# A change to a kernel

A Trainium2 kernel in raw Bass. Each change is traced through the code before it is run; then its result is given, and at the end why.

## The inputs

From the reference program:

~~~python
D_MODEL = 1024
BATCH = 1
SEQ = 512
DEPTH = 1
DEC_BATCH = 1
DEC_SEQ = 64
PAST_LEN = 256
CHUNK = 64
HEAD_DIM = 64
A_HEADS = 8
A_KV_HEADS = 2
A_GROUP = A_HEADS // A_KV_HEADS
WINDOW = 128
WIN_CHUNKS = WINDOW // CHUNK
B_HEADS = 8
FOX_BLOCK = 128
ROPE_THETA = 10000.0
ATTN_SCALE = HEAD_DIM ** -0.5
A_Q = A_HEADS * HEAD_DIM
A_KV = A_KV_HEADS * HEAD_DIM
B_W = B_HEADS * HEAD_DIM
IN_COLS = A_Q + 2 * A_KV + 3 * B_W + B_HEADS + 2 * D_MODEL
PEER_HEADS = 8
N_SUBKEYS = 128
N_EXPERTS = N_SUBKEYS * N_SUBKEYS
PEER_TOPK = 16
PEER_KEY_DIM = 256
PEER_HALF = PEER_KEY_DIM // 2
PEER_BLOCK = 128
RMS_EPS = 1e-6
FGATE_BIAS_INIT = 3.0
kernel_name = 'hybrid_swa_fox_peer_stream_step'
_drawn_inputs = setup_inputs
def setup_inputs(seed: int = 0) -> dict:
    key = jax.random.key(seed)
    ks = jax.random.split(key, 20)
    f32 = jnp.float32
    def nrm(k, shape, scale):
        return jax.random.normal(k, shape, f32) * scale
    swa_rows = min(WINDOW, PAST_LEN)
    return {
        'x_prompt': nrm(ks[0], (BATCH, SEQ, D_MODEL), 1.0),
        'x_sample': nrm(ks[1], (DEC_BATCH, DEC_SEQ, D_MODEL), 1.0),
        'cache_swa_k': nrm(ks[2], (DEPTH, DEC_BATCH, swa_rows, A_KV_HEADS, HEAD_DIM), 1.0),
        'cache_swa_v': nrm(ks[3], (DEPTH, DEC_BATCH, swa_rows, A_KV_HEADS, HEAD_DIM), 1.0),
        'cache_fox_k': nrm(ks[4], (DEPTH, DEC_BATCH, PAST_LEN, B_HEADS, HEAD_DIM), 1.0),
        'cache_fox_v': nrm(ks[5], (DEPTH, DEC_BATCH, PAST_LEN, B_HEADS, HEAD_DIM), 1.0),
        'cache_fox_logf': jax.nn.log_sigmoid(FGATE_BIAS_INIT + nrm(ks[6], (DEPTH, DEC_BATCH, PAST_LEN, B_HEADS), 0.5)),
        'g_mix': 1.0 + nrm(ks[7], (DEPTH, D_MODEL), 0.02),
        'w_in': nrm(ks[8], (DEPTH, D_MODEL, IN_COLS), D_MODEL ** -0.5),
        'b_fgate': FGATE_BIAS_INIT + nrm(ks[9], (DEPTH, B_HEADS), 0.1),
        'sinks': nrm(ks[10], (DEPTH, A_HEADS), 0.5),
        'w_a_out': nrm(ks[11], (DEPTH, A_Q, D_MODEL), A_Q ** -0.5),
        'w_b_out': nrm(ks[12], (DEPTH, B_W, D_MODEL), B_W ** -0.5),
        'w_out': nrm(ks[13], (DEPTH, D_MODEL, D_MODEL), D_MODEL ** -0.5),
        'g_ffn': 1.0 + nrm(ks[14], (DEPTH, D_MODEL), 0.02),
        'w_pq': nrm(ks[15], (DEPTH, D_MODEL, PEER_HEADS * PEER_KEY_DIM), D_MODEL ** -0.5),
        'peer_sub_keys': nrm(ks[16], (DEPTH, PEER_HEADS, 2, N_SUBKEYS, PEER_HALF), PEER_HALF ** -0.5),
        'peer_u': nrm(ks[17], (DEPTH, N_EXPERTS, D_MODEL), D_MODEL ** -0.5),
        'peer_v': nrm(ks[18], (DEPTH, N_EXPERTS, D_MODEL), 0.2),
        'g_final': 1.0 + nrm(ks[19], (D_MODEL,), 0.02),
    }
def setup_inputs(seed=0):
    import zlib
    import numpy as np
    out = dict(_drawn_inputs(seed))
    spreads = {}
    factors = {'cache_fox_logf': 44.352, 'g_mix': 2.846, 'sinks': 64.0, 'g_ffn': 11.28, 'g_final': 7.998}
    for name, (base, spread) in spreads.items():
        noise = np.random.default_rng([zlib.crc32(name.encode()), seed]).standard_normal(out[name].shape)
        drawn = base * np.exp(spread * noise) if base else spread * noise
        out[name] = __import__('jax').numpy.asarray(drawn.astype(out[name].dtype))
    for name, factor in factors.items():
        out[name] = (out[name] * factor).astype(out[name].dtype)
    return out
~~~

## The kernel

This version passes the check below. Parts that the changes do not touch are left out, as marked.

~~~python
from contextlib import ExitStack
import numpy as np
import concourse.bass as bass
from concourse import mybir
ALU = mybir.AluOpType
ACT = mybir.ActivationFunctionType
AX_X = mybir.AxisListType.X
F32 = mybir.dt.float32
U32 = mybir.dt.uint32
P = 128
D = 1024
KC = D // P
SEQ, DEC, PAST = 512, 64, 256
HD = 64
HEADS = 8
KV = 2
GRP = HEADS // KV
# ... lines 18 to 23 left out
ROWS = [P, P, P, P, DEC]
# ... lines 25 to 27 left out
NSUB = 128
GROUP = TOPK
RING = 8
UNIT = 2 * GROUP
# ... lines 32 to 47 left out
TILE_ORDER = (0, 1, 4, 2, 3)
NORM_TILES = 3 * TILE_ORDER
PROJ = [("qa", 0), ("qa", 1), ("kv", 0), ("qb", 0), ("qb", 1), ("kb", 0), ("kb", 1), ("vb", 0), ("vb", 1)]
PC = 256
STAGED = ("qa", "kv", "qb", "kb")
STAGES = 4
# ... lines 54 to 60 left out
QUERY = KC * PC + 2 * NSUB
C_IDENT, C_G, C_CAUSAL, C_COS, C_SIN, C_IOTA, C_UPPER, C_END = 0, 128, 144, 272, 432, 592, 608, 736
def part_of(t):
    return next(part for part in PART if t in PART[part])
def column_of(t):
    return P * PART[part_of(t)].index(t)
# ... lines 67 to 87 left out
def turn_of_row(m):
    return sum(slot_of_row(k) == slot_of_row(m) for k in range(m + 1))
COLLECTED = TILE_ORDER
assert list(COLLECTED) == sorted(range(TILES), key=lambda t: gathers_of_tile(t)[-1])
def tick_of_sum(n, i):
# ... lines 93 to 112 stand in the diff
    us = TOKENS[part] * 4 / 2400
    return [(("gate", part, m, w), us * (KC if w < 2 else KC // 2)) for m in range(KC) for w in (b, b + 2)]
def output_items(part):
    out, waiting = [], []
    for q in range(4):
# ... lines 118 to 124 left out
def project_items(part):
# ... lines 126 to 128 left out
    for n, (c, half) in enumerate(PROJ):
        for t in PART[part]:
# ... lines 131 to 135 left out
            last = half == 1 or c == "kv"
            waiting = (c, t) if last and c in STAGED else None
# ... lines 138 to 194 left out
    before = first_front()
# ... lines 196 to 218 left out
        for part in PART:
# ... lines 220 to 270 left out
        _, part, v = item
# ... lines 272 to 284 left out
        _, part, m, w = item
# ... lines 286 to 306 left out
def layer(nc, x_prompt, x_sample, w_proj, w_forget, w_gate, w_z, w_out, w_pq,
# ... lines 308 to 310 left out
    before, slots = plan()
# ... lines 312 to 319 left out
        for job in jobs_of(item):
# ... lines 321 to 347 left out
    with ExitStack() as ctx:
        def sb(name, shape, dt=F32):
            return ctx.enter_context(nc.sbuf_tensor(name, shape, dt))
        def sem(name):
            return ctx.enter_context(nc.semaphore(name))
        qx = sb("qx", [P, 5120])
        qT = {"A": qx[:, 0:1024].rearrange("p (b n) -> p b n", b=8),
# ... lines 355 to 414 left out
        probs, probsT, y_rows = work[:, 0:512], work[:, 512:1024], work[:, 1024:1536]
# ... lines 416 to 419 left out
        ident = const[:, C_IDENT:C_IDENT + P]
        causal = const[:, C_CAUSAL:C_CAUSAL + P]
# ... lines 422 to 426 left out
        one = const[:, C_IOTA + 1:C_IOTA + 2]
        g_row = sb("g_row", [P, D])
        negF = sb("negF", [HEADS, SEQ])
        negF_s = sb("negF_s", [HEADS, PAST + DEC])
        bias_f = sb("bias_f", [P, HEADS])
        sink = sb("sink", [P, HEADS])
        neg_sink = sb("neg_sink", [P, HEADS])
        raw_f = sb("raw_f", [P, TILES, HEADS])
        f_tmp = sb("f_tmp", [P, 6, 2 * HEADS])
        logf = sb("logf", [P, TILES, HEADS])
        cache_f = sb("cache_f", [P, 2, HEADS])
        w_f = sb("w_f", [P, KC, HEADS])
# ... lines 439 to 444 stand in the diff
        inv_first, inv_out = stat[:, 3, 0:1], stat[:, 3, norm_of(0, 1):norm_of(0, 1) + 1]
        spread = sb("spread", [P, 8 * ROW + 24])
        dots_sb = sb("dots_sb", [P, 2, GROUP])
        weights_sb = sb("weights_sb", [P, 2, UNIT])
# ... lines 449 to 475 left out
        rowmax_ready = sem("rowmax_ready")
# ... lines 477 to 489 left out
        u_free = sem("u_free")
        v_free = sem("v_free")
        gelu_ready = sem("gelu_ready")
        weights_ready = sem("weights_ready")
# ... lines 494 to 499 stand in the diff
        gate_spread = sem("gate_spread")
        diag_ready = sem("diag_ready")
        row_summed = sem("row_summed")
        def bank_of(job):
            return bank[jobs[job][0]]
# ... lines 505 to 507 left out
        def used(eng, job):
            b, turn = jobs[job]
            eng.wait_ge(bank_used[b], turn + 1)
        def release(job):
            return bank_used[jobs[job][0]]
# ... lines 513 to 539 left out
        def stores_of_stage(b, upto=None):
            keys = [k for k, n in staged_number.items() if n % STAGES == b and (upto is None or n < upto)]
# ... lines 542 to 544 left out
        def _(sp):
            def load_x(t):
                src = x_prompt[P * t:P * t + P, :] if t < 4 else x_sample
                sp.dma_start(x_of(t)[0:ROWS[t], :], src).then_inc(x_first_loaded[t], 16)
            def load_piece(n):
# ... lines 550 to 552 left out
                src = {"proj": w_proj, "gate": w_gate, "z": w_z, "wout": w_out, "query": w_pq}[kind][i]
                sp.dma_start(piece_ap(by_number[n]), src).then_inc(w_loaded[slot_of[n]], 16)
# ... lines 555 to 557 left out
            def load_half(n, cols, landed):
                sp.dma_start(piece_ap(by_number[n])[:, cols], w_proj[by_number[n][2]][:, cols]).then_inc(landed, 16)
# ... lines 560 to 568 left out
            for dst, src in ((w_f[:], w_forget), (sink[:], sinks.partition_broadcast(P)),
                             (bias_f[:], b_fgate.partition_broadcast(P))):
                sp.dma_start(dst, src).then_inc(small_loaded, 16)
# ... lines 572 to 580 left out
            for dst, src in ((cache_f[:], fox_logf), (kaT_s[:, 0:WINDOW], swa_kT),
                             (kbT_s[:, :, 0:PAST], fox_kT), (cache_va, swa_v), (cache_vb, fox_v)):
                sp.dma_start(dst, src).then_inc(cache_loaded, 16)
            for dst, src in ((s_swa_k, swa_k), (s_swa_v, swa_v)):
                sp.dma_start(dst[0:WINDOW - DEC, :], src[DEC:WINDOW, :]).then_inc(outputs_stored, 16)
            for n, w in enumerate(by_number):
# ... lines 587 to 593 left out
                if w[0] == "wout" and i == 1 and part != "A":
                    used(sp, ("gate", part, KC - 1, 3))
                    for t in PART[part]:
                        if t < 4:
                            sp.dma_start(x_of(t), x_prompt[P * t:P * t + P, :]).then_inc(x_loaded, 16)
                        else:
                            for half in range(2):
                                sp.dma_start(x_of(t)[DEC * half:DEC * half + DEC, :], x_sample).then_inc(x_loaded, 16)
# ... lines 602 to 604 left out
            for n in range(10, 15):
# ... lines 606 to 608 left out
                sp.dma_start(dst, final[t][0:ROWS[t], :]).then_inc(y_stored, 16)
# ... lines 610 to 671 left out
        def _(pe):
# ... lines 673 to 679 left out
            def front(item):
# ... lines 681 to 689 left out
                if kind == "nt":
                    n = item[1]
                    t = NORM_TILES[n]
                    src = x_of(t) if n < 5 else h2_of(t)
# ... lines 694 to 735 left out
                elif kind == "tr":
# ... lines 737 to 747 left out
                    src = stage[:, staged_number[(c, t)] % STAGES, :]
# ... lines 749 to 752 left out
                elif kind == "cumulate":
                    sample = [(P, cache_f[:, 0, :]), (P, cache_f[:, 1, :]), (DEC, logf[0:DEC, 4, :])]
                    prompt = [(P, logf[:, t, :]) for t in range(4)]
                    pe.wait_ge(logf_step, {"A": 5, "B": 10, "C": 15}[item[1]])
                    if item[1] == "B":
                        pe.wait_ge(cache_loaded, 16 * 5)
                    for n in CUMULATED[item[1]]:
                        blocks, first, end = ((prompt, 0, 1), (prompt, 1, 2), (sample, 0, 3), (prompt, 2, 4))[n]
                        ps = take_bank(("cumulate", n))
                        for j in range(first, end):
                            cols = slice(P * (j - first), P * (j - first) + blocks[j][0])
                            for i in range(j + 1):
                                rows = blocks[i][0]
                                sum_of = upper if i == j else one.broadcast_to([P, P])
                                mm = nc.tensor.matmul(ps[0:HEADS, cols], blocks[i][1], sum_of[0:rows, 0:blocks[j][0]],
                                                      start=(i == 0), stop=(i == j))
                        done(mm, ("cumulate", n))
                elif kind == "att":
                    attention(item)
                elif kind == "ytr":
# ... lines 773 to 781 stand in the diff
                    n = TOKENS[part]
                    if m == 0 and w4 >= 2:
                        for t in PART[part]:
                            used(pe, ("ytr", t, ("swa", "fox")[w4 - 2]))
# ... lines 786 to 791 left out
                    else:
                        wv = piece_ap(w).rearrange("p (k n) -> p k n", k=4)[:, :, P * (m % 4):P * (m % 4) + P]
                        for k in range(4):
                            mm = nc.tensor.matmul(ps[:, 0:n], wv[:, k, :], qT[part][:, 4 * (w4 - 2) + k, :],
# ... lines 796 to 828 left out
                elif kind == "wout":
                    _, part, q, t = item
                    pe.wait_ge(mixed_ready, 3 * KC if part == "B" else 4 * KC)
# ... lines 832 to 850 left out
                elif kind == "h":
# ... lines 852 to 860 left out
                    for half in range(2):
                        cols = slice(512 * half, 512 * half + 512)
# ... lines 863 to 874 left out
                elif kind == "even":
# ... lines 876 to 878 left out
                    keys = piece_ap(w)[:, KC * PC:QUERY]
# ... lines 880 to 883 left out
                elif kind == "score":
                    t, h = group_place(item[1])
                    h += t == 4
                    used(pe, query_job(t, h))
                    ps = take_bank(item)
                    keys = piece_ap(w)[:, KC * PC:QUERY]
                    for p2 in range(2):
                        qp_t = qp_of[part_of(t)]
                        first = column_of(t)
                        q = q_odd[:, p2, :] if t == 4 else qp_t[:, h % qp_t.shape[1], p2, first:first + P]
                        mm = nc.tensor.matmul(ps[:, P * p2:P * p2 + P], q, keys[:, P * p2:P * p2 + P],
                                              start=True, stop=True)
                    done(mm, item)
            def attention(item):
                _, part, v = item
# ... lines 899 to 905 stand in the diff
                        pe.wait_ge(cache_loaded, 16 * 5)
                    if v == 0:
                        for pt in PART[part]:
                            for cc in ("qa", "kv"):
                                used(pe, ("tr", cc, pt))
                    if v == len(us) // 2:
                        for pt in PART[part]:
                            for cc in ("qb", "kb"):
                                used(pe, ("tr", cc, pt))
                            if part == "A":
                                used(pe, ("block", "vb"))
                            else:
                                for piece in (7, 8):
                                    used(pe, ("proj", piece, pt))
                        for i in CUMULATED[part]:
# ... lines 921 to 959 stand in the diff
                for r in range(4):
                    out = ps[32 * r:32 * r + 32, 0:UNIT].rearrange("p (i c) -> p i c", c=4)
                    mm = nc.tensor.matmul(out, columns, rows[:, r, :, :], start=True, stop=True)
                return mm
            def expert_sums(n, i):
                t = tile_of_unit(n)
                mine = units_of_tile(t)
                k = COLLECTED.index(t)
# ... lines 968 to 972 left out
                if i == 0:
                    used(pe, ("spread", n))
# ... lines 975 to 978 left out
                for half in range(2):
                    for c in range(4):
                        low = 32 * (c % strips)
# ... lines 982 to 1012 left out
        def _(act):
            def copy_out(job, dst, src, scale=1.0):
                nc.scalar.activation(dst, src, ACT.Copy, scale=scale).then_inc(release(job), 1)
            def front(item):
                kind = item[0]
                if kind == "norm":
# ... lines 1019 to 1021 left out
                    src = x_of(t)[0:r, :]
# ... lines 1023 to 1033 left out
                    nc.scalar.activation(dst, src, ACT.Square, accum_out=stat[0:r, 0, n:n + 1]).then_inc(
# ... lines 1035 to 1038 left out
                elif kind == "nt" and item[1]:
# ... lines 1040 to 1042 left out
                    for half in range(2):
                        job = ("nt", n, half)
                        full(act, job)
                        src = bank_of(job)[:].rearrange("p (b n) -> p b n", b=4)[:, :, 0:ROWS[t]]
# ... lines 1047 to 1068 left out
                elif kind == "block" and item[2][1] == KC and item[1] in ("qb", "kb", "vb"):
# ... lines 1070 to 1072 left out
                    into = vb[:, 0, :] if c == "vb" else stage[:, staged_number[(c, 0)], :]
# ... lines 1074 to 1077 left out
                elif kind == "tr":
# ... lines 1079 to 1092 left out
                    src = bank_of(item)[:].rearrange("p (b n) -> p b n", b=4)[:, :, 0:r]
# ... lines 1094 to 1102 left out
                elif kind == "logf":
                    step, n = {"A": (0, HEADS), "B": (5, 2 * HEADS), "C": (10, 2 * HEADS)}[item[1]]
                    act.wait_ge(logf_step, step + 1)
                    nc.scalar.activation(f_tmp[:, 2, 0:n], f_tmp[:, 1, 0:n], ACT.Exp).then_inc(logf_step, 1)
# ... lines 1107 to 1109 left out
                    if item[1] == "A":
                        act.dma_start(p_logf[0:P, :], logf[:, 0, :]).then_inc(outputs_stored, 16)
                    elif item[1] == "B":
                        act.dma_start(p_logf[P:2 * P, :], logf[:, 1, :]).then_inc(outputs_stored, 16)
                        act.dma_start(s_logf, logf[0:DEC, 4, :]).then_inc(outputs_stored, 16)
# ... lines 1115 to 1117 left out
                elif kind == "att":
                    _, part, v = item
                    us = units(part)
                    if part == "A" and v == 0:
                        nc.scalar.activation(root_tmp[:, 1:2], root_tmp[:, 0:1], ACT.Exp)
# ... lines 1123 to 1140 stand in the diff
                        full(act, job)
# ... lines 1142 to 1165 stand in the diff
                    full(act, item)
                    src = bank_of(item)[:].rearrange("p (b n) -> p b n", b=4)[:, :, 0:ROWS[t]]
                    copy_out(item, qT[part_of(t)][:, first:first + 4, column_of(t):column_of(t) + ROWS[t]], src)
                elif kind == "gate_rows" and item[3][1] == KC:
                    job, q, b = item[:-1], item[1], item[2]
                    full(act, job)
                    copy_out(job, gate_rows[:, b, 512 * q:512 * q + 512], bank_of(job)[:], inv_first)
                elif kind == "sigmoid":
                    b = item[1]
                    used(act, ("gate_rows", 1, b))
# ... lines 1176 to 1186 left out
                elif kind == "gate" and item[3] < 2:
# ... lines 1188 to 1193 left out
                    nc.scalar.activation(gate_sig[:, 0:n], bank_of(item)[:, 0:n], ACT.Sigmoid).then_inc(
# ... lines 1195 to 1208 left out
                elif kind == "score":
# ... lines 1210 to 1213 left out
                    if g in plain and plain.index(g) >= 2:
                        act.wait_ge(selected, plain[plain.index(g) - 2] + 1)
                    copy_out(item, scores_of(g)[first:P, :], bank_of(item)[first:P, 0:2 * NSUB])
                elif kind == "spread":
# ... lines 1218 to 1223 left out
                    for r in range(4):
                        low, high = 32 * r, 32 * r + 32
                        src = bank_of(item)[low:high, 0:UNIT].rearrange("p (i c) -> p i c", c=4)
# ... lines 1227 to 1229 left out
                    ins.then_inc(release(item), 1)
                elif kind == "weights":
                    act.wait_ge(best_ready, item[1] + 1)
                    nc.scalar.activation(best_e[:], best[:], ACT.Exp, bias=small[:, 0:1],
                                         scale=inv_out if group_place(item[1])[0] == 0 else 1.0, accum_out=small[:, 1:2]).then_inc(exp_ready, 1)
# ... lines 1235 to 1242 left out
            def weigh_row(m):
# ... lines 1244 to 1249 left out
                nc.scalar.activation(diag[:, m % DIAGS, :], diag[:, m % DIAGS, :], ACT.Copy, scale=d).then_inc(
# ... lines 1251 to 1274 left out
        def _(dve):
            chain = [0]
            def step(ins):
                chain[0] += 1
                ins.then_inc(vector_chain, 1)
                return chain[0]
            def behind(n):
                dve.wait_ge(vector_chain, n)
            def front(item):
                kind = item[0]
                if kind == "norm":
# ... lines 1286 to 1288 left out
                    src = x_of(t)[0:r, :]
                    dst = src if n < 5 else h2_of(t) if n < 10 else final[t]
                    dve.wait_ge(squares_summed, n + 1)
                    nc.vector.tensor_scalar(stat[0:r, 1, n:n + 1], stat[0:r, 0, n:n + 1], 1.0 / D, EPS,
                                            ALU.mult, ALU.add).then_inc(mean_ready, 1)
# ... lines 1294 to 1305 left out
                elif kind == "turn_out" or item == ("nt", 0):
                    stage_of = int(kind == "turn_out")
                    for job in jobs_of(item):
                        half = job[2]
                        full(dve, job)
                        nc.vector.tensor_tensor(
                            hT["A"][:, 4 * half:4 * half + 4, :], bank_of(job)[:].rearrange("p (b n) -> p b n", b=4),
                            g_col[:, stage_of, 4 * half:4 * half + 4].unsqueeze(2).broadcast_to([P, 4, P]),
                            ALU.mult).then_inc(release(job), 1)
                elif kind == "proj":
                    project(item)
                elif kind == "forget":
                    t = item[1]
                    full(dve, item)
                    into, ps = raw_f[0:ROWS[t], TILE_ORDER.index(t), :], bank_of(item)[0:ROWS[t], 0:HEADS]
                    if t == 0:
                        nc.vector.tensor_scalar(into, ps, inv_first, None, ALU.mult).then_inc(release(item), 1)
                    else:
                        nc.vector.tensor_copy(into, ps).then_inc(release(item), 1)
                elif kind == "logf":
# ... lines 1326 to 1336 left out
                    nc.vector.tensor_scalar(u, e, 1.0, None, ALU.add).then_inc(logf_step, 1)
# ... lines 1338 to 1350 left out
                    else:
                        into = logf[:, 0:1, :] if item[1] == "A" else logf[:, 2:4, :]
                        nc.vector.scalar_tensor_tensor(into.rearrange("p t h -> p (t h)"), z, 0.0, ln,
                                                       ALU.min, ALU.subtract).then_inc(logf_step, 1)
                elif kind == "cumulate":
                    for i in CUMULATED[item[1]]:
                        dst = (negF[:, 0:P], negF[:, P:2 * P], negF_s[:], negF[:, 2 * P:SEQ])[i]
                        job = ("cumulate", i)
                        full(dve, job)
                        nc.vector.tensor_scalar(dst, bank_of(job)[0:HEADS, 0:dst.shape[1]], -1.0, None,
                                                ALU.mult).then_inc(release(job), 1)
                elif kind == "att":
# ... lines 1363 to 1377 stand in the diff
                    n = TOKENS[part]
                    full(dve, item)
                    if m == 0 and w4 == 2:
                        upto = len(STAGED) * (3 if part == "B" else TILES)
# ... lines 1382 to 1384 left out
                    used(dve, ("gate", part, m, w4 - 2))
                    ps = bank_of(item)
                    into = mixed[part][:, m, :]
                    if w4 == 2:
                        if part == "B":
                            nc.vector.tensor_tensor(into[:, n:n + DEC], ps[:, P:n], gate_sig[:, P:n],
                                                    ALU.mult).then_inc(mixed_ready, 1)
                        nc.vector.tensor_tensor(into[:, 0:n], ps[:, 0:n], gate_sig[:, 0:n],
                                                ALU.mult).then_inc(release(item), 1)
                    else:
                        dve.wait_ge(mixed_ready, KC + 2 * m if part == "B" else 3 * KC + m)
                        nc.vector.tensor_tensor(gate_tmp[:, 0:n], ps[:, 0:n], gate_sig[:, 0:n],
                                                ALU.mult).then_inc(release(item), 1)
                        used(dve, item)
                        if part == "B":
                            nc.vector.tensor_tensor(into[:, n:n + DEC], into[:, n:n + DEC], gate_tmp[:, P:n],
                                                    ALU.add).then_inc(mixed_ready, 1)
                        nc.vector.tensor_tensor(into[:, 0:n], into[:, 0:n], gate_tmp[:, 0:n],
                                                ALU.add).then_inc(mixed_ready, 1)
                elif kind == "block" and item[2][1] == KC and item[1] in ("kv", "qa"):
                    project_block(item[1])
                elif kind == "z_mix":
                    _, q, b = item
                    job = ("z_rows", q, b)
                    cols = slice(512 * q, 512 * q + 512)
# ... lines 1410 to 1412 left out
                    if b == 0:
                        nc.vector.tensor_tensor(mixed_rows[:, cols], ps[:], gate_rows[:, 0, cols],
                                                ALU.mult).then_inc(release(job), 1)
                    else:
                        if q:
                            dve.wait_ge(rows_mixed, q)
                        nc.vector.tensor_tensor(gate_wide, ps[:], gate_rows[:, 1, cols], ALU.mult).then_inc(
                            release(job), 1)
                        used(dve, job)
                        nc.vector.tensor_tensor(mixed_rows[:, cols], mixed_rows[:, cols], gate_wide,
                                                ALU.add).then_inc(rows_mixed, 1)
                elif kind == "wout_rows" and item[2][1] == KC:
# ... lines 1425 to 1427 left out
                    cols = slice(512 * q, 512 * q + 512)
                    nc.vector.tensor_tensor(x_of(0)[:, cols], x_again[:, cols], bank_of(job)[:], ALU.add).then_inc(
                        release(job), 1)
                elif kind == "wout":
                    _, part, q, t = item
                    full(dve, item)
                    dve.wait_ge(x_loaded, 16 * {"B": 3, "C": 5}[part])
                    xv = x_of(t)[:, 256 * q:256 * q + 256]
                    nc.vector.tensor_tensor(xv, xv, bank_of(item)[:, 0:256], ALU.add).then_inc(release(item), 1)
                elif kind in ("halves", "sums", "places", "weights"):
                    select(kind, item[1])
                elif kind == "places_t":
# ... lines 1440 to 1443 left out
                    nc.vector.tensor_copy(idx_v[:, n % 2, :], bank_of(item)[:, 0:UNIT]).then_inc(release(item), 1)
# ... lines 1445 to 1456 left out
            def project_block(c):
# ... lines 1458 to 1474 left out
                ins.then_inc(release(job), 1)
# ... lines 1476 to 1483 left out
                lo, hi = (Ellipsis, slice(0, HD // 2)), (Ellipsis, slice(HD // 2, HD))
                nc.vector.tensor_tensor(out[lo], cv[lo], sv[hi], ALU.subtract)
                nc.vector.tensor_tensor(out[hi], cv[hi], sv[lo], ALU.add).then_inc(roped, 1)
            def project(item):
# ... lines 1488 to 1509 left out
                def halves(a):
                    return a[0:r, 0:w].rearrange("p (a b) -> p a b", b=HD // 2)
                nc.vector.tensor_tensor(halves(rope_c), halves(ps), table(cos), ALU.mult)
                nc.vector.tensor_tensor(halves(rope_s), halves(ps), table(sin), ALU.mult).then_inc(release(item), 1)
                used(dve, item)
                cv, sv = (a[0:r, 0:w].rearrange("p (i d) -> p i d", d=HD) for a in (rope_c, rope_s))
                if c == "qa":
                    out = dst.rearrange("p (i k d) -> p i k d", i=GRP, k=KV)[:, :, half, :]
                else:
                    out = dst[:, 0:w].rearrange("p (i d) -> p i d", d=HD)
                lo, hi = slice(0, HD // 2), slice(HD // 2, HD)
                nc.vector.tensor_tensor(out[:, :, lo], cv[:, :, lo], sv[:, :, hi], ALU.subtract)
                nc.vector.tensor_tensor(out[:, :, hi], cv[:, :, hi], sv[:, :, lo], ALU.add).then_inc(roped, 1)
            def attention(item):
                _, part, v = item
                us = units(part)
# ... lines 1526 to 1539 stand in the diff
                            behind(step(nc.vector.memset(ps[0:HD, HD:P], MASKED)))
# ... lines 1541 to 1552 stand in the diff
                step(nc.vector.tensor_scalar(place_u[:, 1, span], place_u[:, 0, span], 4, None, ALU.logical_shift_right))
                behind(step(nc.vector.tensor_scalar(place_u[:, 2, span], place_u[:, 0, span], TOPK - 1, None,
                                                    ALU.bitwise_and)))
                behind(step(nc.vector.tensor_copy(place_f[:, :, span], place_u[:, 1:3, span])))
                hot = onehot[:, 0:n, :]
                for i in range(2):
                    behind(step(nc.vector.tensor_tensor(
                        hot, place_f[:, i, span].unsqueeze(2).broadcast_to([P, n, TOPK]),
                        iota.unsqueeze(1).broadcast_to([P, n, TOPK]), ALU.is_equal)))
                    behind(step(nc.vector.tensor_tensor(
                        hot, hot, top_f[:, i, :].unsqueeze(1).broadcast_to([P, n, TOPK]), ALU.mult)))
                    behind(step(nc.vector.tensor_reduce(picked[:, i, span], hot, AX_X, ALU.add)))
                return nc.vector.scalar_tensor_tensor(
                    experts[:, g % KEPT * GROUP + first:g % KEPT * GROUP + end], picked[:, 0, span], float(NSUB),
                    picked[:, 1, span], ALU.mult, ALU.add)
            def select(part, g):
# ... lines 1569 to 1571 left out
                cols = kept(g)
# ... lines 1573 to 1614 left out
                else:
# ... lines 1616 to 1619 left out
                    nc.vector.tensor_scalar(gates[:, cols], best_e[:], small[:, 2:3], None, ALU.mult).then_inc(
                        selected, 1)
            def dot(i):
# ... lines 1623 to 1625 left out
                if i == gathers_of_tile(t)[0]:
                    dve.wait_ge(h_turned, COLLECTED.index(t) + 1)
                u = u_ring[:, i % RING, :]
                nc.vector.scalar_tensor_tensor(u, u, 1.0, h_psum[:], ALU.mult, ALU.mult,
                                               accum_out=dots_sb[:, g % 2, j:j + 1]).then_inc(u_free, 1)
            def dot_row(m):
# ... lines 1632 to 1635 left out
                if SPLIT + m == gathers_of_tile(t)[0]:
                    dve.wait_ge(h_turned, COLLECTED.index(t) + 1)
                u = uv_ring[:, slot, 0:D]
                nc.vector.scalar_tensor_tensor(u, u, 1.0, h_psum[:], ALU.mult, ALU.mult,
                                               accum_out=dots_sb[:, g % 2, j:j + 1]).then_inc(row_dotted, 1)
# ... lines 1641 to 1664 left out
def constants(g_mix, g_ffn):
# ... lines 1666 to 1668 left out
    row, col = np.arange(P)[:, None], np.arange(P)[None, :]
    c[:, C_CAUSAL:C_CAUSAL + P] = np.where(col <= row, 0.0, MASKED)
    half = HD // 2
# ... lines 1672 to 1680 left out
def kernel(x_prompt, x_sample, cache_swa_k, cache_swa_v, cache_fox_k, cache_fox_v, cache_fox_logf, g_mix, w_in,
# ... lines 1682 to 1691 left out
    keys = np.asarray(peer_sub_keys)[0].transpose(0, 3, 1, 2).reshape(HEADS, P, 2 * NSUB)
# ... lines 1693 to 1722 left out
~~~

## The check

Each version is built for the chip and then run in the instruction-level simulator with its race detector on. The run must end, and the outputs must be finite and agree with the reference within bounds. A version can fail by a data race, a semaphore race, a deadlock, NaN or inf, wrong values, a read of memory that it has not written, or a refusal by the build. The simulator fills memory that was never written with NaN and refuses most reads of bytes that still belong to an earlier tile.

## Change 1, to the kernel above

~~~diff
--- before.py
+++ after.py
@@ -93,20 +93,24 @@
     return n * UNIT + 4 * i + 3 + LEAD
 def branches(part):
     return [(t, br) for br in ("swa", "fox") for t in PART[part]]
+def heads_of_tile(t):
+    return HEADS // 2 if t == 4 else HEADS
+def pair_of_heads(br, p):
+    return (p, p + GRP) if br == "swa" else (2 * p, 2 * p + 1)
 def units(part):
-    return [(t, br, h) for t, br in branches(part) for h in range(HEADS)]
+    return [(t, br, h) for t, br in branches(part) for h in range(heads_of_tile(t))]
 def branch_number(t, br):
     return (branches("A") + branches("B") + branches("C")).index((t, br))
 def unit_number(t, br, h):
-    return branch_number(t, br) * HEADS + h
+    return (units("A") + units("B") + units("C")).index((t, br, h))
 def attention_items(part):
     n = len(units(part))
     out = ([], [], [])
     for v in range(n + 2):
         here = out[0 if v < n // 2 else 1 if v < n // 2 + 2 else 2]
         here.append((("att", part, v), ATTENTION_COST))
-        if v >= 9 and (v - 9) % 8 == 0:
-            t_br = branches(part)[(v - 9) // 8]
+        if v >= 2 and units(part)[v - 2][2] == heads_of_tile(units(part)[v - 2][0]) - 1:
+            t_br = units(part)[v - 2][0:2]
             here += [(("divide",) + t_br, 0.0), (("ytr",) + t_br, 1.0)]
     return out
 def gate_items(part, b):
@@ -439,6 +443,8 @@
         negm = sb("negm", [P, 2, HEADS])
         lsum = sb("lsum", [P, 2, HEADS])
         sink_e = sb("sink_e", [P, 2, HEADS])
+        sink_pair = sb("sink_pair", [P, 2, HEADS // 2])
+        causal_pair = sb("causal_pair", [P, DEC])
         rinv = sb("rinv", [P, HEADS])
         root_tmp = sb("root_tmp", [P, 2])
         stat = sb("stat", [P, 4, 15])
@@ -494,6 +500,8 @@
         spread_cleared = sem("spread_cleared")
         collected = sem("collected")
         h_turned = sem("h_turned")
+        pair_scored = sem("pair_scored")
+        half_turned = sem("half_turned")
         row_landed = [sem(f"row_landed{i}") for i in range(RING)]
         row_dotted = sem("row_dotted")
         row_gelu = sem("row_gelu")
@@ -773,9 +781,19 @@
                     _, t, br = item
                     pe.wait_ge(y_ready, branch_number(t, br) + 1)
                     ps = take_bank(item)
-                    for b in range(4):
-                        mm = nc.tensor.transpose(ps[:, P * b:P * b + ROWS[t]], y_rows[0:ROWS[t], P * b:P * b + P],
-                                                 ident[0:ROWS[t], 0:ROWS[t]])
+                    if t < 4:
+                        for b in range(4):
+                            mm = nc.tensor.transpose(ps[:, P * b:P * b + P], y_rows[:, P * b:P * b + P], ident)
+                    else:
+                        for half in range(2):
+                            for p in range(HEADS // 2):
+                                head = pair_of_heads(br, p)[half]
+                                low, into = slice(DEC * half, DEC * half + DEC), DEC * (head % 2)
+                                mm = nc.tensor.matmul(ps[into:into + HD, P * (head // 2):P * (head // 2) + DEC],
+                                                         y_rows[low, HD * p:HD * p + HD], ident[low, low], start=True, stop=True)
+                            if half == 0:
+                                mm.then_inc(half_turned, 1)
+                                pe.wait_ge(half_turned, 1 + (br == "fox"))
                     done(mm, item)
                 elif kind == "gate":
                     _, part, m, w4 = item
@@ -899,7 +917,7 @@
                 us = units(part)
                 if v < len(us):
                     t, br, h = us[v]
-                    r, c = ROWS[t], column_of(t)
+                    c = column_of(t)
                     kT, first, blocks = key_span(t, br)
                     n = sum(b[0] for b in blocks)
                     if v == 0 and part == "B":
@@ -921,39 +939,53 @@
                             used(pe, ("cumulate", i))
                     job = ("scores", t, br, h)
                     ps = take_bank(job)
-                    if br == "swa":
+                    if t == 4:
+                        for half in range(2):
+                            low = slice(DEC * half, DEC * half + DEC)
+                            head = pair_of_heads(br, h)[half]
+                            q = qT["B"][low, head % GRP if br == "swa" else 4 + h, c:c + DEC]
+                            keys = kT[low, 0:n] if br == "swa" else kT[low, h, 0:n]
+                            mm = nc.tensor.matmul(ps[low, 0:n], q, keys, start=True, stop=(br == "swa"))
+                        if br == "fox":
+                            mm.then_inc(pair_scored, 1)
+                            pe.wait_ge(pair_scored, h + 1)
+                        for half in range(2 if br == "fox" else 0):
+                            head = pair_of_heads(br, h)[half]
+                            mm = nc.tensor.matmul(ps[DEC * half:DEC * half + DEC, 0:n],
+                                                  ident[0:HEADS, head:head + 1].broadcast_to([HEADS, DEC]),
+                                                  negF_s[:, 0:n], start=False, stop=True)
+                    elif br == "swa":
                         lo = HD * (h // GRP)
-                        mm = nc.tensor.matmul(ps[0:r, 0:n], qT[part][lo:lo + HD, h % GRP, c:c + r],
+                        mm = nc.tensor.matmul(ps[:, 0:n], qT[part][lo:lo + HD, h % GRP, c:c + P],
                                               kT[lo:lo + HD, first:first + n], start=True, stop=True)
                     else:
                         lo = HD * (h % 2)
-                        nc.tensor.matmul(ps[0:r, 0:n], qT[part][lo:lo + HD, 4 + h // 2, c:c + r],
+                        nc.tensor.matmul(ps[:, 0:n], qT[part][lo:lo + HD, 4 + h // 2, c:c + P],
                                          kT[lo:lo + HD, h // 2, 0:n], start=True, stop=False)
-                        fs = negF_s if t == 4 else negF
-                        mm = nc.tensor.matmul(ps[0:r, 0:n], ident[0:HEADS, h:h + 1].broadcast_to([HEADS, r]),
-                                              fs[:, 0:n], start=False, stop=True)
+                        mm = nc.tensor.matmul(ps[:, 0:n], ident[0:HEADS, h:h + 1].broadcast_to([HEADS, P]),
+                                              negF[:, 0:n], start=False, stop=True)
                     done(mm, job)
                 if 0 <= v - 1 < len(us):
                     t, br, h = us[v - 1]
-                    r = ROWS[t]
                     job = ("pt", t, br, h)
                     used(pe, ("scores", t, br, h))
                     ps = take_bank(job)
                     for b, (kn, _v) in enumerate(key_span(t, br)[2]):
-                        mm = nc.tensor.transpose(ps[0:kn, P * b:P * b + r], probs[0:r, P * b:P * b + kn],
-                                                 ident[0:r, 0:r])
+                        mm = nc.tensor.transpose(ps[0:kn, P * b:P * b + P], probs[:, P * b:P * b + kn], ident)
                     done(mm, job)
                 if 0 <= v - 2 < len(us):
                     t, br, h = us[v - 2]
-                    r = ROWS[t]
                     job = ("values", t, br, h)
                     used(pe, ("pt", t, br, h))
                     ps = take_bank(job)
                     blocks = key_span(t, br)[2]
-                    col = HD * (h // GRP if br == "swa" else h)
                     for b, (kn, values) in enumerate(blocks):
-                        mm = nc.tensor.matmul(ps[0:r, 0:HD], probsT[0:kn, P * b:P * b + r],
-                                              values[:, col:col + HD], start=(b == 0), stop=(b == len(blocks) - 1))
+                        for half in range(2 if t == 4 else 1):
+                            low = slice(DEC * half, DEC * half + DEC) if t == 4 else slice(0, P)
+                            head = pair_of_heads(br, h)[half] if t == 4 else h
+                            col = HD * (head // GRP if br == "swa" else head)
+                            mm = nc.tensor.matmul(ps[low, 0:HD], probsT[0:kn, P * b + low.start:P * b + low.stop],
+                                                  values[:, col:col + HD], start=(b == 0), stop=(b == len(blocks) - 1))
                     done(mm, job)
             def turn(ps, columns):
                 rows = ident.rearrange("p (c q i) -> p q i c", c=4, q=4)
@@ -1123,18 +1155,18 @@
                         act.wait_ge(small_loaded, 16 * 3)
                     if v < len(us):
                         t, br, h = us[v]
-                        r = ROWS[t]
                         b = branch_number(t, br)
                         n = sum(x[0] for x in key_span(t, br)[2])
                         job = ("scores", t, br, h)
                         act.wait_ge(rowmax_ready, unit_number(t, br, h) + 1)
-                        bias = negm[0:r, b % 2, h:h + 1]
+                        bias = negm[:, b % 2, h:h + 1]
                         if br == "swa":
-                            nc.scalar.activation(sink_e[0:r, b % 2, h:h + 1], sink[0:r, h:h + 1], ACT.Exp, bias=bias)
+                            sink_of = sink_pair[:, 0, h:h + 1] if t == 4 else sink[:, h:h + 1]
+                            nc.scalar.activation(sink_e[:, b % 2, h:h + 1], sink_of, ACT.Exp, bias=bias)
                         if v > 0:
                             full(act, ("pt",) + us[v - 1])
-                        nc.scalar.activation(probs[0:r, 0:n], bank_of(job)[0:r, 0:n], ACT.Exp, bias=bias,
-                                             accum_out=lsum[0:r, b % 2, h:h + 1]).then_inc(release(job), 1)
+                        nc.scalar.activation(probs[:, 0:n], bank_of(job)[:, 0:n], ACT.Exp, bias=bias,
+                                             accum_out=lsum[:, b % 2, h:h + 1]).then_inc(release(job), 1)
                     if 0 <= v - 1 < len(us):
                         t, br, h = us[v - 1]
                         job = ("pt", t, br, h)
@@ -1142,24 +1174,20 @@
                         if v - 2 >= 0:
                             full(act, ("values",) + us[v - 2])
                         blocks = key_span(t, br)[2]
-                        whole = [b for b in blocks if b[0] == P]
+                        nw = sum(b[0] == P for b in blocks)
                         src = bank_of(job)
-                        if ROWS[t] == P:
-                            copy_out(job, probsT[:, 0:P * len(blocks)], src[:, 0:P * len(blocks)])
+                        if nw == len(blocks):
+                            copy_out(job, probsT[:, 0:P * nw], src[:, 0:P * nw])
                         else:
-                            nw = len(whole)
-                            nc.scalar.activation(
-                                probsT[:, 0:P * nw].rearrange("p (b n) -> p b n", b=nw)[:, :, 0:DEC],
-                                src[:, 0:P * nw].rearrange("p (b n) -> p b n", b=nw)[:, :, 0:DEC], ACT.Copy)
-                            copy_out(job, probsT[0:DEC, P * nw:P * nw + DEC], src[0:DEC, P * nw:P * nw + DEC])
+                            nc.scalar.activation(probsT[:, 0:P * nw], src[:, 0:P * nw], ACT.Copy)
+                            copy_out(job, probsT[0:DEC, P * nw:P * nw + P], src[0:DEC, P * nw:P * nw + P])
                     if 0 <= v - 2 < len(us):
                         t, br, h = us[v - 2]
-                        r = ROWS[t]
                         job = ("values", t, br, h)
                         full(act, job)
                         if h == 0 and v - 2 > 0:
                             full(act, ("ytr",) + us[v - 3][0:2])
-                        copy_out(job, y_rows[0:r, HD * h:HD * h + HD], bank_of(job)[0:r, 0:HD])
+                        copy_out(job, y_rows[:, HD * h:HD * h + HD], bank_of(job)[:, 0:HD])
                 elif kind == "ytr":
                     _, t, br = item
                     first = 4 * (br == "fox")
@@ -1363,15 +1391,15 @@
                     attention(item)
                 elif kind == "divide":
                     _, t, br = item
-                    r = ROWS[t]
+                    n = heads_of_tile(t)
                     b = branch_number(t, br) % 2
-                    used(dve, ("values", t, br, HEADS - 1))
+                    used(dve, ("values", t, br, n - 1))
                     if br == "swa":
-                        behind(step(nc.vector.tensor_tensor(lsum[0:r, b, :], lsum[0:r, b, :], sink_e[0:r, b, :],
+                        behind(step(nc.vector.tensor_tensor(lsum[:, b, 0:n], lsum[:, b, 0:n], sink_e[:, b, 0:n],
                                                             ALU.add)))
-                    behind(step(nc.vector.reciprocal(rinv[0:r, :], lsum[0:r, b, :])))
-                    yv = y_rows[0:r, :].rearrange("p (h d) -> p h d", h=HEADS)
-                    nc.vector.tensor_tensor(yv, yv, rinv[0:r, :].unsqueeze(2).broadcast_to([r, HEADS, HD]),
+                    behind(step(nc.vector.reciprocal(rinv[:, 0:n], lsum[:, b, 0:n])))
+                    yv = y_rows[:, 0:HD * n].rearrange("p (h d) -> p h d", h=n)
+                    nc.vector.tensor_tensor(yv, yv, rinv[:, 0:n].unsqueeze(2).broadcast_to([P, n, HD]),
                                             ALU.mult).then_inc(y_ready, 1)
                 elif kind == "gate" and item[3] >= 2:
                     _, part, m, w4 = item
@@ -1526,14 +1554,20 @@
                 if part == "A" and v == 0:
                     dve.wait_ge(small_loaded, 16 * 3)
                     behind(step(nc.vector.tensor_scalar(neg_sink[:], sink[:], -1.0, None, ALU.mult)))
+                if part == "B" and v == 0:
+                    for half in range(2):
+                        low = slice(DEC * half, DEC * half + DEC)
+                        cols = slice(GRP * half, GRP * half + GRP)
+                        step(nc.vector.tensor_copy(sink_pair[low, 0, :], sink[low, cols]))
+                        step(nc.vector.tensor_copy(sink_pair[low, 1, :], neg_sink[low, cols]))
+                        behind(step(nc.vector.tensor_copy(causal_pair[low, :], causal[low, low])))
                 if v < len(us):
                     t, br, h = us[v]
-                    r = ROWS[t]
                     b = branch_number(t, br) % 2
                     n = sum(x[0] for x in key_span(t, br)[2])
                     job = ("scores", t, br, h)
                     ps = bank_of(job)
-                    dst = negm[0:r, b, h:h + 1]
+                    dst = negm[:, b, h:h + 1]
                     full(dve, job)
                     if br == "swa":
                         if t == 0:
@@ -1541,12 +1575,13 @@
                         elif t < 4:
                             step(nc.vector.memset(ps[0:HD, 3 * HD:4 * HD], MASKED))
                             behind(step(nc.vector.memset(ps[HD:P, 0:HD], MASKED)))
-                        behind(step(nc.vector.tensor_reduce(dst, ps[0:r, 0:n], AX_X, ALU.max, negate=True)))
-                        nc.vector.tensor_tensor(dst, dst, neg_sink[0:r, h:h + 1], ALU.min).then_inc(rowmax_ready, 1)
+                        behind(step(nc.vector.tensor_reduce(dst, ps[:, 0:n], AX_X, ALU.max, negate=True)))
+                        neg_of = sink_pair[:, 1, h:h + 1] if t == 4 else neg_sink[:, h:h + 1]
+                        nc.vector.tensor_tensor(dst, dst, neg_of, ALU.min).then_inc(rowmax_ready, 1)
                     else:
-                        last = ps[0:r, n - r:n]
-                        behind(step(nc.vector.tensor_tensor(last, last, causal[0:r, 0:r], ALU.add)))
-                        nc.vector.tensor_reduce(dst, ps[0:r, 0:n], AX_X, ALU.max, negate=True).then_inc(
+                        last, hidden = (ps[:, n - DEC:n], causal_pair[:]) if t == 4 else (ps[:, n - P:n], causal)
+                        behind(step(nc.vector.tensor_tensor(last, last, hidden, ALU.add)))
+                        nc.vector.tensor_reduce(dst, ps[:, 0:n], AX_X, ALU.max, negate=True).then_inc(
                             rowmax_ready, 1)
             def places(g, first, end):
                 n, span = end - first, slice(first, end)
~~~

### Trace

1. Hunks in order.
- Helpers: `heads_of_tile(4)` = 4, `pair_of_heads`, shorter `units`, `unit_number` by index, divide/ytr placement.
- SBUF: `sink_pair` [128,2,4] and `causal_pair` [128,64], 288 bytes per partition. Two semaphores: `pair_scored`, `half_turned`.
- PE ytr: tile 4 becomes eight matmuls in two row halves.
- PE scores, pt, values: tile 4 puts one head of a pair on partitions 0-63 and the other on 64-127.
- ACT: full 128 rows of `probs`, `lsum`, `sink_e`, `y_rows`; `probsT` tail of 64 rows by 128 columns.
- DVE: divide over n heads, the pair constants, row maximum and mask.

2. Unit counts. The diff's part B waits fit tiles 1 and 4. `units("B")` is then 8 + 4 + 8 + 4 = 24. `v == len(us) // 2` is 12, the first fox unit (1,"fox",0), so the `qb`, `kb` and `CUMULATED` waits still precede the first fox score. The waits for `qa` and `kv` cover both tiles at v = 0. `unit_number` indexes A, B, C in the order in which DVE raises `rowmax_ready`, once per unit. For (4,"swa",0) it is 16 + 8 = 24, and ACT waits for 25. The count agrees.

3. Is each divide after its last head? The new test fires when `units(part)[v - 2][2]` is the last head: in part B at v = 9, 13, 21, 25. At v = 13 PE issues the values of unit 11, (4,"swa",3), ACT copies it in the same item, and DVE waits `used(dve, ("values", t, br, n - 1))` with n = 4. That job exists. `jobs_of` and the planner are left out; the printed call sites form names from `units`, and nothing printed still names head 7 of tile 4.

4. Swa scores of tile 4. For h = 0, heads are 0 and 4. Half 0 uses `qT["B"][0:64, 0, c:c+64]` and `kT[0:64, 0:n]`; half 1 uses block 4 % 4 = 0 and partitions 64-127, the second KV head. n is 128 + 64 = 192. The old slice began at `first`; its value for tile 4 sits in the left-out `key_span`, though `kaT_s[:, 0:WINDOW]` receives the cache at column 0. The results fill `ps[0:64]` and `ps[64:128]`, so all 128 rows exist.

5. Can those two matmuls collide? They use row tiles 0 and 64 in one bank with no wait between them. The Trainium skill's PSUM page quotes the vendor that different row tiles may not access one bank at the same time; its measurement of the row-tile collision is for one bank × 32-partition quadrant, and its rule is to guard by bank × quadrant. Here the quadrants are {0,1} and {2,3}, so that measured condition is absent. The vendor's broader wording leaves some risk.

6. Fox scores of tile 4. Half 0 writes quadrants 0-1, half 1 writes 2-3, both `start=True, stop=False`. The bias matmuls contract over partitions 0-7, row tile 0, and one of them writes quadrants 2-3 that row tile 64 wrote. Could these overlap? `mm.then_inc(pair_scored, 1)` rides on half 1 and `pe.wait_ge(pair_scored, h + 1)` stands before the bias. Matmuls complete in program order, so h = 0 waits for 1 and h = 3 for 4. There are four increments in all, from one engine. The second start clears only its own quadrants' bits, so both biases accumulate. Head 2h + half, key block h and q block 4 + h equal the old `h // 2` forms. n = 256 + 64 = 320 fits 512 columns.

7. pt and values. ACT writes `probs[:, 0:n]` on 128 rows, so the transposes read written bytes. For fox, outputs are 128, 128 and 64 rows by 128 columns. ACT copies columns 0:256 on all partitions, then `probsT[0:64, 256:384]`; the values matmul with kn = 64 reads exactly those rows. For swa nw = 1. In values, `start=(b == 0)` occurs once per half, in separate quadrants, so block 0 of half 1 leaves half 0's bits alone. Both halves contract from partition 0. `col` uses head // 4 = 0 and 1 for swa and the head for fox. For prompt tiles, the old code already copied whole 128-row blocks, so nw equals the block count there.

8. ytr. For swa p = 1, half 0: head 1, into = 64, column block 0; half 1: head 5, into = 64, block 2. Over both halves heads 0-7 fill four blocks, both partition halves, columns 0:64, which is what ACT reads with `0:ROWS[t]`. Row tiles 0 and 64 do meet in quadrants 2-3 here; is that ordered? `half_turned` rises on the last half-0 matmul and PE waits for 1 (swa) or 2 (fox). The stationary [64,64] and `ident[low, low]` share partitions, and no sum accumulates across matmuls.

9. New constants. At part B v = 0, half 1 copies `sink[64:128, 4:8]` into `sink_pair[64:128, 0, :]`, matching pair (p, p + 4). Inputs and outputs start at the same partition. `behind` waits for the last of three counts in each half, and the chain rises by one per step, so all six copies are finished. ACT reads `sink_pair` only after `rowmax_ready`, raised by a later DVE instruction. `causal[64:128, 64:128]` is the same lower triangle as the first quarter. Part A's attention already used `causal`, `sink` and `neg_sink` on DVE, so their loads are ordered.

10. Does a shorter branch break the two-deep `negm`, `lsum`, `sink_e`? (4,"swa") spans v = 8 to 11, and (1,"fox") starts at v = 12 in the slot of (1,"swa"). ACT at v = 10, copying unit 8 with h = 0, waits for `full(act, ("ytr", 1, "swa"))`, which follows y_ready and thus the divide that read `lsum`. v = 12 is later on the same queue. For `negm`, PE has waited for scores v − 2 to be consumed before it issues scores v, and the reuse distance is 12.

11. DVE operands. `tensor_tensor` on `ps[:, 256:320]` with `causal_pair` has one PSUM input. `neg_of` is [128,1] in SBUF. In divide, `lsum[:, b, 0:4]` and `y_rows[:, 0:256]` were all written by ACT for 128 rows. No `r` remains in the changed attention blocks. The SBUF total cannot be formed; growth is small.

12. Weighing. No certain fault appears. The riskiest new access is row tile 64 against row tile 0 in one PSUM bank: `pe.wait_ge(pair_scored, h + 1)` and `pe.wait_ge(half_turned, 1 + (br == "fox"))` close it wherever quadrants meet, and elsewhere the quadrants are disjoint. A stricter whole-bank rule would give a data race first; hidden planner code is the other residue. The forecast is a pass.

Verdict before the run: it passes the check (chance of passing: 77 in 100).

### Result

The version passed the check. It also gave the right result on a Trainium2 chip.

## Why change 1 passed

A near version was refused by the build:

~~~text
AssertionError: matmul: the stationary operand (lhsT) lowers to [[736, 8], [1, 2], [0, 64]], which must be a [K, M] pattern with exactly one free dimension (got 3 dims including the partition dim); slice or rearrange lhsT so its free dims merge (the compiler back end: "RHS AP can only have one free dimension")
  line 677, in layer: @block.tensor
  line 1033, in _: front(item)
  line 777, in front: attention(item)
  line 946, in attention: mm = nc.tensor.matmul(ps[:, 0:n], both, negF_s[:, 0:n], start=False, stop=True)
~~~

From that version to this one (the hunks that bear on the fault; one other is left out):

~~~diff
--- before.py
+++ after.py
@@ -501,4 +501,6 @@
         collected = sem("collected")
         h_turned = sem("h_turned")
+        pair_scored = sem("pair_scored")
+        half_turned = sem("half_turned")
         row_landed = [sem(f"row_landed{i}") for i in range(RING)]
         row_dotted = sem("row_dotted")
@@ -943,6 +948,11 @@
                             mm = nc.tensor.matmul(ps[low, 0:n], q, keys, start=True, stop=(br == "swa"))
                         if br == "fox":
-                            both = ident[0:HEADS, 2 * h:2 * h + 2].unsqueeze(2).broadcast_to([HEADS, 2, DEC])
-                            mm = nc.tensor.matmul(ps[:, 0:n], both, negF_s[:, 0:n], start=False, stop=True)
+                            mm.then_inc(pair_scored, 1)
+                            pe.wait_ge(pair_scored, h + 1)
+                        for half in range(2 if br == "fox" else 0):
+                            head = pair_of_heads(br, h)[half]
+                            mm = nc.tensor.matmul(ps[DEC * half:DEC * half + DEC, 0:n],
+                                                  ident[0:HEADS, head:head + 1].broadcast_to([HEADS, DEC]),
+                                                  negF_s[:, 0:n], start=False, stop=True)
                     elif br == "swa":
                         lo = HD * (h // GRP)
~~~

The riskiest place is the fox score of tile 4, where two heads share one bank. The near version used one bias matmul for both, with `ident[0:HEADS, 2 * h:2 * h + 2].unsqueeze(2).broadcast_to([HEADS, 2, DEC])` as the stationary operand. The message prints it as `[[736, 8], [1, 2], [0, 64]]`: two free dimensions, since steps 1 and 0 cannot merge. The deciding rule, from the message, is that lhsT must have exactly one free dimension.

This version issues one matmul per half with `ident[0:HEADS, head:head + 1].broadcast_to([HEADS, DEC])`. That leaves 8 partitions and one free dimension of 64 with step 0, and the output is cut to `ps[DEC * half:DEC * half + DEC, 0:n]`.

The near version also lacked both waits. Its transposes are not printed, but without `half_turned` nothing ordered the row halves where swa heads 0 and 4 go from different row tiles to the same quadrants; its bias matmul followed row tile 64 into quadrants 2-3. The Trainium skill's PSUM page says different row tiles of one tiling mode writing one bank × quadrant raise a collision, so the row halves of the transposes were likely a fault, not run because the build stopped first. Here `pe.wait_ge(pair_scored, h + 1)` and `pe.wait_ge(half_turned, 1 + (br == "fox"))` order both places.

The trace in hindsight. Steps 6 and 8 carried the forecast: they closed the row-tile order with the two waits, and their counts (1 to 4 for `pair_scored`, 1 and 2 for `half_turned`) recount correctly. Step 8 names quadrants 2-3; swa heads 0 and 4 also meet in quadrants 0-1, under the same wait.

The trace did not test the bias matmul's stationary pattern, the rule that refused the near version; step 6 examined that matmul for order and bits alone. The doubt of steps 5 and 12, two row tiles in one bank on disjoint quadrants, gave a right result on the chip in the version as run. Steps 4 and 7 rested partly on the left-out `key_span`, and step 3 on the left-out `jobs_of`.

To carry over. When two heads are packed into one PSUM bank, check that each matmul's stationary operand keeps exactly one free dimension after broadcasting, and that matmuls from different row tiles of one tiling mode which reach the same quadrant have a completion wait or an explicit drain between them.
